# A change to a kernel

A Trainium2 kernel in raw Bass. Each change is traced through the code before it is run; then its result is given, and at the end why.

## The inputs

From the reference program:

~~~python
D_MODEL = 1024
BATCH = 1
SEQ = 512
DEPTH = 2
HEAD_DIM = 64
N_GROUPS = D_MODEL // HEAD_DIM
N_MEM_HEADS = 4
N_MIX_HEADS = N_GROUPS - N_MEM_HEADS
D_MIX = N_MIX_HEADS * HEAD_DIM
D_MEM = N_MEM_HEADS * HEAD_DIM
CHUNK = 128
Q_BLOCK = 128
N_MEM_TOKENS = 256
D_FF = 4 * D_MODEL
N_A_LAYERS = DEPTH - DEPTH // 2
N_B_LAYERS = DEPTH // 2
DN_ALPHA = (2 * DEPTH) ** 0.25
DN_BETA = (8 * DEPTH) ** -0.25
LN_EPS = 1e-5
kernel_name = "yoco_gmlp_fox_memory_hybrid"
_drawn_inputs = setup_inputs
def setup_inputs(seed: int = 0) -> dict:
    key = jax.random.key(seed)
    ks = jax.random.split(key, 20)
    f32 = jnp.float32
    d = D_MODEL
    nrm = lambda k, shp: jax.random.normal(k, shp, f32)
    x = nrm(ks[0], (BATCH, SEQ, d))
    mem = nrm(ks[1], (BATCH, N_MEM_TOKENS, d))
    a_w_in = nrm(ks[2], (N_A_LAYERS, d, 2 * D_MIX + D_MEM)) * d ** -0.5
    a_sgu_ln_g = 1.0 + 0.02 * nrm(ks[3], (N_A_LAYERS, D_MIX))
    a_sgu_ln_b = 0.02 * nrm(ks[4], (N_A_LAYERS, D_MIX))
    a_w_s = nrm(ks[5], (N_A_LAYERS, N_MIX_HEADS, CHUNK, CHUNK)) * (0.5 * CHUNK ** -0.5)
    a_b_s = 1.0 + 0.02 * nrm(ks[6], (N_A_LAYERS, N_MIX_HEADS, CHUNK))
    kv_wk = nrm(ks[7], (d, D_MIX)) * d ** -0.5
    kv_wv = nrm(ks[8], (d, D_MIX)) * d ** -0.5 * DN_BETA
    kv_wf = nrm(ks[9], (d, N_MIX_HEADS)) * d ** -0.5
    kv_w = jnp.concatenate([kv_wk, kv_wv, kv_wf], axis=-1)
    kv_b_f = jnp.linspace(1.0, 6.0, N_MIX_HEADS, dtype=f32) + 0.01 * nrm(ks[10], (N_MIX_HEADS,))
    b_w_q = nrm(ks[11], (N_B_LAYERS, d, D_MIX + D_MEM)) * d ** -0.5
    mk = nrm(ks[12], (DEPTH, d, D_MEM)) * d ** -0.5
    mv = nrm(ks[13], (DEPTH, d, D_MEM)) * d ** -0.5 * DN_BETA
    mem_w_kv = jnp.concatenate([mk, mv], axis=-1)
    w_o = nrm(ks[14], (DEPTH, D_MIX + D_MEM, d)) * (D_MIX + D_MEM) ** -0.5 * DN_BETA
    ln_g = 1.0 + 0.02 * nrm(ks[15], (DEPTH, 2, d))
    ln_b = 0.02 * nrm(ks[16], (DEPTH, 2, d))
    w_up = nrm(ks[17], (DEPTH, d, D_FF)) * d ** -0.5
    w_down = nrm(ks[18], (DEPTH, D_FF, d)) * D_FF ** -0.5 * DN_BETA
    return {"x": x, "mem": mem, "a_w_in": a_w_in, "a_sgu_ln_g": a_sgu_ln_g,
            "a_sgu_ln_b": a_sgu_ln_b, "a_w_s": a_w_s, "a_b_s": a_b_s,
            "kv_w": kv_w, "kv_b_f": kv_b_f, "b_w_q": b_w_q, "mem_w_kv": mem_w_kv,
            "w_o": w_o, "ln_g": ln_g, "ln_b": ln_b, "w_up": w_up, "w_down": w_down}
def setup_inputs(seed=0):
    import zlib
    import numpy as np
    out = dict(_drawn_inputs(seed))
    spreads = {}
    factors = {'mem': 4.469, 'a_sgu_ln_g': 28.711, 'a_sgu_ln_b': 29.714, 'a_b_s': 8.0, 'mem_w_kv': 3.627}
    for name, (base, spread) in spreads.items():
        noise = np.random.default_rng([zlib.crc32(name.encode()), seed]).standard_normal(out[name].shape)
        drawn = base * np.exp(spread * noise) if base else spread * noise
        out[name] = __import__('jax').numpy.asarray(drawn.astype(out[name].dtype))
    for name, factor in factors.items():
        out[name] = (out[name] * factor).astype(out[name].dtype)
    return out
~~~

## The kernel

This version passes the check below. Parts that the changes do not touch are left out, as marked.

~~~python
from contextlib import ExitStack
import concourse.bass as bass
from concourse import mybir
from concourse.alu_op_type import AluOpType as ALU
ACT = mybir.ActivationFunctionType
AX = mybir.AxisListType
F32 = mybir.dt.float32
F32R = mybir.dt.float32r
P = 128
HALF = P // 2
MASKED = -1.0e37
LN_EPS = 1e-5
class Pos:
    def __init__(self, base, trip=None, step=0):
        self.base, self.trip, self.step = base, trip, step
    def at(self, off=0, mul=1):
        n = self.base * mul + off
        return n if self.trip is None else self.trip * (self.step * mul) + n
    def half(self, off=0):
        n = (self.base + off) // 2
        return n if self.trip is None else self.trip * (self.step // 2) + n
    def plus(self, off):
        return Pos(self.base + off, self.trip, self.step)
    def times(self, mul, off=0):
        return Pos(self.base * mul + off, self.trip, self.step * mul)
    @property
    def slot(self):
        return self.base % 2
def wait(engine, semaphore, value):
    if not (isinstance(value, int) and value <= 0):
        engine.wait_ge(semaphore, value)
def trunk_kernel(nc, x, mem, a_w_in, a_sgu_ln_g, a_sgu_ln_b, a_w_s, a_b_s, kv_w, kv_b_f, b_w_q,
                 mem_w_kv, w_o, ln_g, ln_b, w_up, w_down, out):
    _, T, D = x.shape
    M = mem.shape[1]
    KT = D // P
    TT = T // P
    MT = M // P
    HEADS = a_w_s.shape[1]
    PAIRS = HEADS // 2
    DMIX = HEADS * HALF
    MEMPAIRS = (D - DMIX) // P
    FF = w_up.shape[2]
    FT = FF // P // 2
# ... lines 45 to 49 left out
    B_AV = G_AV = 4
    B_AQ = G_AQ = 10
    B_AU = G_AU = 12
    B_WO, G_WO = [18, 114], [18, 98]
    B_UP = [[28, 60], [122, 154]]
    G_UP = [[28, 52], [106, 130]]
    B_DN = [[44, 76], [138, 170]]
    G_DN = [[44, 68], [122, 146]]
# ... lines 58 to 64 stand in the diff
    H_STEP = [8, 13]
    Q_MEM, Q_AQ, Q_BQ, Q_FOX = [0, 4], 2, 6, 8
    ctx = ExitStack()
    with ctx:
        def psum(name):
            return ctx.enter_context(nc.psum_tensor(name, [P, 512], F32))
        def sem(name):
            return ctx.enter_context(nc.semaphore(name))
        base = [(nc.sbuf_base + 63) // 64 * 64]
        def put(name, shape, dtype, offset=None):
            size = 4
            for n in shape[1:]:
                size *= n
            if offset is None:
                offset = base[0]
                base[0] += (size + 63) // 64 * 64
            assert offset + size <= nc.sbuf_usable_end, (name, offset + size)
            return nc.alloc_sbuf_tensor_at(name, shape, dtype, offset=offset)
        K1 = 1024
        X0 = base[0]
        x_hi = put("x_hi", [P, KT, T], F32R)
        x_lo = put("x_lo", [P, KT, T], F32R)
        w_hi = put("w_hi", [P, 2, KT, P], F32R)
        w_lo = put("w_lo", [P, 2, KT, P], F32R)
        x32 = put("x32", [P, KT, T], F32)
# ... lines 90 to 97 left out
        ones_f = put("ones_f", [P, P], F32)
# ... lines 99 to 104 left out
        par = put("par", [P, 64], F32)
# ... lines 106 to 116 left out
        v_tmp = put("v_tmp", [P, 2, T], F32)
        probs = put("probs", [P, 2, T], F32)
        top = base[0]
        mix_hi = put("mix_hi", [P, KT, T], F32R, top)
        mix_lo = put("mix_lo", [P, KT, T], F32R, top + 16 * K1)
        qm_hi = put("qm_hi", [P, MEMPAIRS, T], F32R, top + 32 * K1)
        qm_lo = put("qm_lo", [P, MEMPAIRS, T], F32R, top + 36 * K1)
        A0 = top + 40 * K1
        u_t = put("u_t", [P, PAIRS, T], F32, A0)
        z_nat = put("z_nat", [P, TT, DMIX], F32, A0 + 12 * K1)
        pa_hi = put("pa_hi", [P, 2, MT, T], F32R, A0 + 24 * K1)
# ... lines 128 to 134 stand in the diff
        g_all = put("g_all", [P, DMIX], F32, A0 + 65 * K1)
        b_all = put("b_all", [P, DMIX], F32, A0 + 68 * K1)
        memt_hi = put("memt_hi", [P, KT, M], F32R, top)
        memt_lo = put("memt_lo", [P, KT, M], F32R, top + 8 * K1)
        mem_nat = put("mem_nat", [P, MT, D], F32, top + 16 * K1)
        ws_raw = put("ws_raw", [P, HEADS, P], F32, top + 24 * K1)
        x_nat = put("x_nat", [P, TT, D], F32, top + 30 * K1)
# ... lines 142 to 161 left out
        h_hi = put("h_hi", [P, FT, T], F32R, top)
        h_lo = put("h_lo", [P, FT, T], F32R, top + 32 * K1)
# ... lines 164 to 177 left out
        mem2_nat = put("mem2_nat", [P, MT, D], F32, L0 + 24 * K1)
# ... lines 179 to 191 left out
        proj = [psum("proj0"), psum("proj1")]
        sc = [psum("sc0"), psum("sc1")]
        tr = [psum("tr0"), psum("tr1")]
        pv = [psum("pv0"), psum("pv1")]
        w_landed = [sem("w_landed0"), sem("w_landed1")]
        w_hi_ready, w_split = sem("w_hi_ready"), sem("w_split")
        w_used = sem("w_used")
        proj_free = [sem("proj_free0"), sem("proj_free1")]
        qk_hi = sem("qk_hi")
        tr_done, tr_hi, tr_free = sem("tr_done"), sem("tr_hi"), sem("tr_free")
        x_split, x_hi_ready, x_ready = sem("x_split"), sem("x_hi_ready"), sem("x_ready")
        mem_landed, x_landed, ws_landed = sem("mem_landed"), sem("x_landed"), sem("ws_landed")
        par_landed, sgu_landed, wf_landed = sem("par_landed"), sem("sgu_landed"), sem("wf_landed")
        const_ready, const_r, ws_masked = sem("const_ready"), sem("const_r"), sem("ws_masked")
        pool_step = sem("pool_step")
        bn_step, zn_ready, zg_ready = sem("bn_step"), sem("zn_ready"), sem("zg_ready")
        zg_step = sem("zg_step")
        z_hi_ready, z_ready = sem("z_hi_ready"), sem("z_ready")
        sgu_done, sgu_added, sgu_gated = sem("sgu_done"), sem("sgu_added"), sem("sgu_gated")
        sgu_hi, sgu_ready = sem("sgu_hi"), sem("sgu_ready")
        sc_done, max_done, exp_done = sem("sc_done"), sem("max_done"), sem("exp_done")
        inv_done, probs_ready = sem("inv_done"), sem("probs_ready")
        pv_done, mix_hi_ready, mix_ready = sem("pv_done"), sem("mix_hi_ready"), sem("mix_ready")
# ... lines 215 to 222 left out
        stat_done, spread_ready, spread_done = sem("stat_done"), sem("spread_ready"), sem("spread_done")
        ln_step, ln_root = sem("ln_step"), sem("ln_root")
        bn_root, u_ready = sem("bn_root"), sem("u_ready")
        fin_scaled, fin_moved, fin_ready = sem("fin_scaled"), sem("fin_moved"), sem("fin_ready")
        y_counted, y_step, y_rooted = sem("y_counted"), sem("y_step"), sem("y_rooted")
        y_centred, y_scaled, y_gained = sem("y_centred"), sem("y_scaled"), sem("y_gained")
        y_done, y_last, y_stored = sem("y_done"), sem("y_last"), sem("y_stored")
        out_landed = sem("out_landed")
        block = ctx.enter_context(nc.Block())
        def x32_tile(j):
# ... lines 233 to 238 stand in the diff
            return s.times(8, H_STEP[s.base >= STEP_B] + u)
        def fox(s):
            return STEP_FOX <= s.base < STEP_LAST
        def step_kind(s):
            return s.plus(-STEP_FOX) if fox(s) else Pos({0: 0, 1: 1, STEP_B: 0, STEP_LAST: 1}[s.base])
# ... lines 244 to 306 left out
        def _(pe):
            def products(target, terms, start=True, stop=True):
                for n, (lhs, rhs) in enumerate(terms):
                    last = pe.matmul(target, lhs, rhs, start=start and n == 0,
                                     stop=stop and n == len(terms) - 1)
                return last
            def block_terms(b, k, hi, lo):
                return [(w_hi[:, b.slot, k], hi), (w_hi[:, b.slot, k], lo), (w_lo[:, b.slot, k], hi)]
            def project(b, g, hi, lo, columns=T, order=range(KT), ready=None, parts=(0, KT),
                        start=True, stop=True):
                bank = proj[g.slot]
                for n in range(*parts):
                    k = order[n]
                    if n == 0:
                        pe.wait_ge(w_split, b.at(1))
                        if start:
                            wait(pe, proj_free[g.slot], g.half())
                    if ready:
                        ready(n)
                    last = products(bank[:, 0:columns], block_terms(b, k, hi[:, k], lo[:, k]),
                                    start and n == 0, stop and n == KT - 1)
                if parts[1] == KT:
                    last.then_inc(w_used, 1)
            def transposes(t, pieces):
                wait(pe, tr_free, t.at(-1))
                at = 0
                for piece in pieces:
                    rows, n = piece.shape[0], piece.shape[-1]
                    last = pe.transpose(tr[t.slot][0:n, at:at + rows], piece, ident[0:rows, 0:rows])
# ... lines 336 to 342 stand in the diff
                if c == 0:
                    pe.wait_ge(tr_free, T_MEM[layer] + 4)
                project(Pos(B_MEM[layer][c]), Pos(G_MEM[layer][c]), mem_hi[layer], mem_lo[layer], M, parts=parts)
            def memory_values(layer):
                for c in range(2, 4):
                    g = Pos(G_MEM[layer][c])
                    pe.wait_ge(proj_free[g.slot], g.half(2))
                transposes(Pos(T_MV[layer]), [v_tmp[:, c, m * P:(m + 1) * P] for m in range(MT) for c in range(2)])
# ... lines 351 to 400 left out
            def pair_step(s, b=None, g=None, values=None, extra=None):
# ... lines 402 to 416 left out
                turn(s, 7)
                filler(9)
# ... lines 419 to 430 stand in the diff
                    if layer:
                        pe.wait_ge(mix_ready, 2 * (STEP_B + n) + 2)
                    elif n < 2:
                        pe.wait_ge(mix_ready, 2 * n + 2)
                    else:
                        pe.wait_ge(sgu_ready, 2 * (n - 1))
# ... lines 437 to 444 stand in the diff
                        memory_transposes(1, j - 2)
# ... lines 446 to 465 stand in the diff
                    products(sc[q][:, :], [(ones_f[:, :], spread[:, q])]).then_inc(spread_done, 1)
            def turn_result(j, g):
                pe.wait_ge(proj_free[g.slot], g.half(2))
                transposes(j.plus(T_OUT), [y_in[:, j.slot, t * P:(t + 1) * P] for t in range(TT)])
# ... lines 470 to 481 stand in the diff
                    b, g = B_DN[layer][half], G_DN[layer][half]
                    h0 = (2 * layer + half) * FT
                    def down(b, g, ready=False):
                        for c in range(2):
                            project(b.plus(c), g, h_hi[:, c * KT:(c + 1) * KT], h_lo[:, c * KT:(c + 1) * KT],
                                    ready=(lambda n: pe.wait_ge(h_ready, h0 + c * KT + n + 1)) if ready else None,
                                    start=c == 0, stop=c == 1)
                    if half and layer:
# ... lines 490 to 492 left out
                        with pe.Fori(0, KT // 2 - 1) as i:
                            for j in range(2, 4):
                                down(Pos(b + 2 * j, i, 4), Pos(g + j, i, 2))
                                turn_result(Pos(j - 1, i, 2), Pos(g + j - 1, i, 2))
                        turn_result(Pos(KT - 1), Pos(g + KT - 1))
                        continue
                    for j in range(2):
# ... lines 500 to 508 stand in the diff
                    pe.wait_ge(z_ready, j + 1)
                    both = slice(2 * j, 2 * j + 2)
                    for c in range(2):
                        wait(pe, sgu_added, 2 * (j - 1) + c + 1)
                        for n in range(2):
                            zh, zl = z_hi[:, j % 2, 2 * c + n], z_lo[:, j % 2, 2 * c + n]
                            last = products(sc[c][:, n * 2 * P:(n + 1) * 2 * P],
# ... lines 516 to 532 left out
            def cumulate():
# ... lines 534 to 536 left out
                for t in range(TT):
                    span = tri_r[:, 0:T - t * P]
                    last = products(pv[1][:, t * P:T], [(lf_hi[:, t], span), (lf_lo[:, t], span)],
                                    t == 0, t == TT - 1)
                last.then_inc(cum_done, 1)
            pe.wait_ge(const_ready, 1)
            for n in range(4):
# ... lines 544 to 566 stand in the diff
                pe.wait_ge(proj_free[c], (G_AQ + c) // 2 + 1)
            for s in range(2):
                pair_step(Pos(STEP_A + s), Pos(B_AU + 3 * s), Pos(G_AU + 3 * s))
            spatial_gate()
# ... lines 571 to 588 stand in the diff
            turn_forget_gate()
            pair_step(Pos(STEP_B), Pos(B_FOX), Pos(G_FOX), values=Pos(0))
            cumulate()
            with pe.Fori(0, 2) as i:
# ... lines 593 to 595 left out
            pair_step(Pos(7), Pos(B_FOX + 15), Pos(G_FOX + 15), values=Pos(5))
            pair_step(Pos(8), extra={3: (0, 0), 5: (1, 0), 6: (0, 1), 8: (1, 1), 9: (0, 2)})
            pair_step(Pos(STEP_LAST), extra={0: (1, 2), 2: (0, 3), 4: (1, 3), 6: (0, 4), 8: (0, 5)})
# ... lines 599 to 605 stand in the diff
        def _(act):
            def prepare(b):
                if b.trip is None and b.base >= B_DN[1][1] + 2 * KT:
                    return
                act.wait_ge(w_landed[b.slot], b.half(2) * 16)
                wait(act, w_used, b.at(-1))
                act.copy(w_hi[:, b.slot], w_raw[:, b.slot]).then_inc(w_hi_ready, 1)
            def turned_hi(t, target, source=None):
                act.wait_ge(tr_done, t.at(1))
                act.copy(target, tr[t.slot][:, :] if source is None else source).then_inc(tr_hi, 1)
# ... lines 616 to 618 left out
            def plain(b, g, target, function=ACT.Copy):
                act.wait_ge(w_used, b.at(1))
                act.activation(target, proj[g.slot][:, 0:target.shape[-1]], function).then_inc(proj_free[g.slot], 1)
            def memory_hi(layer, n):
                turned_hi(Pos(T_MEM[layer] + n), mem_hi[layer][:, 2 * n:2 * n + 2],
                          tr[(T_MEM[layer] + n) % 2][:, :].rearrange("p (k m) -> p k m", k=2))
            def memory_projection(layer, c):
                b, g = Pos(B_MEM[layer][c]), Pos(G_MEM[layer][c])
                if c < 2:
                    projected(b, g, mk_hi[:, c, :])
                else:
                    plain(b, g, v_tmp[:, c - 2, 0:M])
            def memory_values(layer):
                turned_hi(Pos(T_MV[layer]), mv_hi[:, :, :], tr[T_MV[layer] % 2][:, :].rearrange("p (m c) -> p m c", m=MT))
# ... lines 633 to 674 left out
            def squares(n, j, g):
                if j.base < 2:
                    act.wait_ge(shifted, 2 * n + j.base + 1)
                else:
                    act.wait_ge(proj_free[g.slot], g.half(2))
                    wait(act, sq_added, j.at((KT - 1) * n - 1))
                act.activation(square[:, j.slot, :], x32_tile(j), ACT.Square).then_inc(sq_ready, 1)
            def shift_source(n, g):
                act.wait_ge(proj_free[g % 2], g // 2 + 1)
                act.copy(shift_in[:, :], x32[:, 0]).then_inc(shift_ready, 1)
            def root(n):
                act.wait_ge(ln_step, 5 * n + 3)
                act.activation(ln_sqrt[:, :], ln_var[:, :], ACT.Sqrt, bias=eps[:, 0:1]).then_inc(ln_root, 1)
# ... lines 688 to 697 stand in the diff
                    .then_inc(tr_free, 1)
            def feed_forward(layer):
                for half in range(2):
# ... lines 701 to 761 left out
            def out_projection(layer):
                g = G_WO[layer]
                for j in range(KT):
# ... lines 765 to 770 left out
                        squares(2 * layer, Pos(1), Pos(g + 1))
                    if j > 1:
# ... lines 773 to 780 stand in the diff
            act.dma_start(g_all[:, :], a_sgu_ln_g.broadcast_to([P, DMIX])).then_inc(sgu_landed, 16)
            act.dma_start(b_all[:, :], a_sgu_ln_b.broadcast_to([P, DMIX])).then_inc(sgu_landed, 16)
            for head in range(2):
                own = a_b_s.rearrange("a (j e) t -> a e j t", e=2)[:, head].broadcast_to([HALF, PAIRS, P])
# ... lines 785 to 833 stand in the diff
            prepare(Pos(27))
            root(0)
            memory_projection(1, 0)
            prepare(Pos(28))
            finish(0, range(2))
            memory_projection(1, 1)
# ... lines 840 to 880 left out
        def _(dve):
            def rest(target, whole, hi):
                return dve.tensor_tensor(target, whole, hi.bitcast(F32), ALU.subtract)
            def prepare(b):
                if b.trip is None and b.base >= B_DN[1][1] + 2 * KT:
                    return
                dve.wait_ge(w_hi_ready, b.at(1))
                rest(w_lo[:, b.slot], w_raw[:, b.slot], w_hi[:, b.slot]).then_inc(w_split, 1)
# ... lines 889 to 899 left out
            def memory_lo(layer, n):
                pair = slice(2 * n, 2 * n + 2)
                turned_lo(Pos(T_MEM[layer] + n), Pos(H_MEM[layer] + n), mem_lo[layer][:, pair], mem_hi[layer][:, pair],
                          tr[(T_MEM[layer] + n) % 2][:, :].rearrange("p (k m) -> p k m", k=2))
            def memory_keys(layer, c):
                projected(Pos(G_MEM[layer][c]), Pos(Q_MEM[layer] + c), mk_lo[:, c, :], mk_hi[:, c, :])
            def memory_values(layer):
                turned_lo(Pos(T_MV[layer]), Pos(H_MV[layer]), mv_lo[:, :, :], mv_hi[:, :, :],
                          tr[T_MV[layer] % 2][:, :].rearrange("p (m c) -> p m c", m=MT))
# ... lines 909 to 1000 left out
            def moments(n):
# ... lines 1002 to 1012 left out
                dve.tensor_tensor(ln_move[:, :], ln_mean[:, :], ln_rstd[:, :], ALU.mult).then_inc(ln_step, 1)
                square_of = ident[:, :].rearrange("p (a c) -> p a c", a=1).broadcast_to([P, TT, P])
                for q, column in enumerate((ln_rstd, ln_move)):
                    if q:
                        dve.wait_ge(ln_step, 5 * n + 5)
                    dve.tensor_tensor(spread[:, q], square_of,
# ... lines 1019 to 1030 stand in the diff
                    last = dve.bn_stats(y_stats[:, t, bass.ds(j.at(), 1), :].rearrange("p a s -> p (a s)"),
                                        y_nat[:, t, bass.ds(j.at(0, P), P)])
                last.then_inc(y_counted, 1)
# ... lines 1034 to 1093 left out
            def out_projection(layer):
                b, g, n = B_WO[layer], G_WO[layer], 2 * layer
                for j in range(KT):
# ... lines 1097 to 1104 left out
                        shifted_residual(n, Pos(b + j), Pos(g + j), Pos(j))
                    if layer == 0 and 2 <= j < 6:
# ... lines 1107 to 1171 stand in the diff
            memory_keys(1, 0)
            prepare(Pos(28))
# ... lines 1174 to 1243 left out
            for n, (t, c) in enumerate(parts):
                if n + 1 < len(parts):
                    centre(*parts[n + 1])
                part = slice(c * D // 2, (c + 1) * D // 2)
                dve.wait_ge(y_centred, n + 1)
                dve.scalar_tensor_tensor(out=y_nat[:, t, part], in0=y_nat[:, t, part], scalar=y_rstd[:, t:t + 1],
                                         in1=b_out[:, part], op0=ALU.mult, op1=ALU.add).then_inc(y_done, 1)
        @block.gpsimd
        def _(pool):
            steps = [0]
            def behind(instruction):
# ... lines 1255 to 1260 stand in the diff
                               pattern=[[-1, P]], channel_multiplier=1).then_inc(const_ready, 1)
            behind(pool.memset(causal[:, :], 0.0))
            pool.affine_select(out=causal[:, :], in_=causal[:, :], compare_op=ALU.is_ge, fill=MASKED, base=0,
                               pattern=[[-1, P]], channel_multiplier=1).then_inc(const_ready, 1)
# ... lines 1265 to 1270 stand in the diff
            behind(pool.memset(head_rows[:, :], 0.0))
            for n, row in enumerate((0, 32, 65, 97)):
                last = pool.affine_select(out=head_rows[:, :], in_=head_rows[:, :], compare_op=ALU.not_equal, fill=1.0,
                                          base=-row, pattern=[[-2, PAIRS]], channel_multiplier=1)
                if n < 3:
                    behind(last)
            last.then_inc(const_ready, 1)
# ... lines 1278 to 1282 left out
            for n in range(TT):
                pool.wait_ge(zn_ready, n + 1)
                pool.tensor_tensor(z_nat[:, n], z_nat[:, n], g_all[:, :], ALU.mult).then_inc(zg_step, 1)
                pool.wait_ge(zg_step, n + 1)
                pool.tensor_tensor(z_nat[:, n], z_nat[:, n], b_all[:, :], ALU.add).then_inc(zg_ready, 1)
            for j in range(PAIRS):
# ... lines 1289 to 1295 stand in the diff
                if j.base < 2 and j.trip is None:
                    pool.wait_ge(shifted, 2 * n + j.base + 1)
                else:
                    pool.wait_ge(proj_free[g.slot], g.half(2))
                for source, added, sums in ((x32_tile(j), sum_added, total), (square[:, j.slot, :], sq_added, total_sq)):
# ... lines 1301 to 1304 left out
                    else:
                        wait(pool, added, j.at(own))
                        pool.tensor_tensor(sums[:, :], sums[:, :], source, ALU.add).then_inc(added, 1)
            def layer_norm(n):
# ... lines 1309 to 1311 left out
                with pool.Fori(0, 2) as i:
                    for j in range(2, 4):
# ... lines 1314 to 1321 stand in the diff
            for c in range(2):
                part = slice(c * D // 2, (c + 1) * D // 2)
                own = y_nat[:, TT - 1, part]
                pool.wait_ge(y_scaled, c + 1)
                pool.tensor_tensor(own, own, g_out[:, part], ALU.mult).then_inc(y_gained, 1)
                pool.wait_ge(y_gained, c + 1)
                pool.tensor_tensor(own, own, b_out[:, part], ALU.add).then_inc(y_last, 1)
# ... lines 1329 to 1344 left out
~~~

## The check

Each version is built for the chip and then run in the instruction-level simulator with its race detector on. The run must end, and the outputs must be finite and agree with the reference within bounds. A version can fail by a data race, a semaphore race, a deadlock, NaN or inf, wrong values, a read of memory that it has not written, or a refusal by the build. The simulator fills memory that was never written with NaN and refuses most reads of bytes that still belong to an earlier tile.

## Change 1, to the kernel above

~~~diff
--- before.py
+++ after.py
@@ -58,7 +58,7 @@
     B_BQ, G_BQ = 94, 78
     B_FOX, G_FOX = 96, 80
     STEP_A, STEP_B, STEP_FOX, STEP_LAST = 0, 2, 3, 9
-    T_MEM, T_MV, T_PAR, T_WS, T_X, T_AV = [0, 39], [4, 43], 5, 6, 9, 17
+    T_MEM, T_X, T_MV, T_AV, T_PAR, T_WS = [0, 39], 4, [12, 43], 13, 19, 20
     T_STEP = [23, 28]
     T_OUT = 108
     H_MEM, H_MV, H_WS = [0, 24], [4, 28], 5
@@ -128,7 +128,7 @@
         pa_lo = put("pa_lo", [P, 2, MT, T], F32R, A0 + 32 * K1)
         z_hi = put("z_hi", [P, 2, TT, P], F32R, A0 + 40 * K1)
         z_lo = put("z_lo", [P, 2, TT, P], F32R, A0 + 44 * K1)
-        gated = put("gated", [P, 2, 2 * P], F32, A0 + 48 * K1)
+        gate_even = put("gate_even", [P, 2, 2 * P], F32, A0 + 48 * K1)
         ws_hi = put("ws_hi", [P, HEADS, P], F32R, A0 + 50 * K1)
         ws_lo = put("ws_lo", [P, HEADS, P], F32R, A0 + 56 * K1)
         bs_all = put("bs_all", [P, PAIRS, P], F32, A0 + 62 * K1)
@@ -233,6 +233,8 @@
             if j.trip is None:
                 return x32[:, j.base, :]
             return x32[:, bass.ds(j.at(), 1), :].rearrange("p a t -> p (a t)")
+        def gated(j, c):
+            return v_tmp[:, c, 0:2 * P] if j % 2 else gate_even[:, c]
         def tr_index(s, u):
             return s.times(8, T_STEP[s.base >= STEP_B] + u)
         def hi_index(s, u):
@@ -336,7 +338,7 @@
                     at += rows
                 last.then_inc(tr_done, 1)
             def memory_transposes(layer, n):
-                pe.wait_ge(mem_landed, 16 * (layer + 1))
+                pe.wait_ge(mem_landed, 16 * (n // 2 + 1) if layer == 0 else 48)
                 transposes(Pos(T_MEM[layer] + n), [mem_in[layer][:, m, k * P:(k + 1) * P]
                                                    for k in (2 * n, 2 * n + 1) for m in range(MT)])
             def memory_projection(layer, c, parts=(0, KT)):
@@ -419,12 +421,21 @@
                 attend(s, 1)
                 if values is not None:
                     turn_values(s, values)
-            def project_two(b, g, hi, lo, ready):
-                for n in range(KT + 3):
-                    if n < KT:
-                        project(b, g, hi, lo, ready=ready, parts=(n, n + 1))
-                    if n >= 3:
-                        project(b.plus(1), g.plus(1), hi, lo, parts=(n - 3, n - 2))
+            def project_two(b, g, n0):
+                pe.wait_ge(w_split, b.at(1))
+                wait(pe, proj_free[g.slot], g.half())
+                bank, slot = proj[g.slot], b.slot
+                for k in range(KT + 3):
+                    if k < KT:
+                        pe.wait_ge(x_hi_ready, n0 + k + 1)
+                        products(bank[:, :], [(w_hi[:, slot, k], x_hi[:, k]), (w_lo[:, slot, k], x_hi[:, k])], k == 0, False)
+                    if 0 < k <= KT:
+                        pe.wait_ge(x_ready, n0 + k)
+                        last = products(bank[:, :], [(w_hi[:, slot, k - 1], x_lo[:, k - 1])], False, k == KT)
+                        if k == KT:
+                            last.then_inc(w_used, 1)
+                    if k >= 3:
+                        project(b.plus(1), g.plus(1), x_hi, x_lo, parts=(k - 3, k - 2))
             out_order = [[6, 7, 0, 1, 2, 3, 4, 5], [6, 0, 1, 2, 3, 4, 5, 7]]
             def out_start(layer, c, n):
                 def ready(n):
@@ -437,8 +448,14 @@
                 project(Pos(B_WO[layer] + c), Pos(G_WO[layer] + c), mix_hi, mix_lo, order=out_order[layer],
                         ready=ready, parts=(n, n + 1))
             def out_projection(layer):
+                b, g = Pos(B_WO[layer]), Pos(G_WO[layer])
                 for j in range(2, KT):
-                    project(Pos(B_WO[layer] + j), Pos(G_WO[layer] + j), mix_hi, mix_lo, order=out_order[layer])
+                    if j == KT - 1:
+                        project(b.plus(j), g.plus(j), mix_hi, mix_lo, order=out_order[layer], parts=(0, 6))
+                        layer_sums(2 * layer, g.base + j, True)
+                        project(b.plus(j), g.plus(j), mix_hi, mix_lo, order=out_order[layer], parts=(6, KT))
+                    else:
+                        project(b.plus(j), g.plus(j), mix_hi, mix_lo, order=out_order[layer])
                     if j == 2:
                         shift_sum(2 * layer)
                     if layer == 0 and j < 6:
@@ -446,20 +463,20 @@
             def shift_sum(n):
                 pe.wait_ge(shift_ready, n + 1)
                 products(sc[0][:, :], [(ones_r[:, :], shift_in[:, :])]).then_inc(shift_done, 1)
-            def layer_sums(n, g):
+            def layer_sums(n, g, early):
                 for bank, added, sums, done, count, last_tile in (
                         (sc[0], sum_added, total, proj_free[g % 2], g // 2 + 1, x32[:, KT - 1]),
                         (sc[1], sq_added, total_sq, sq_ready, KT * (n + 1), square[:, 1])):
-                    for part in (sums, last_tile):
-                        if part is sums:
-                            pe.wait_ge(added, (KT - 1) * (n + 1))
-                        else:
-                            pe.wait_ge(done, count)
-                        for t in range(TT):
-                            last = pe.matmul(bank[:, t:t + 1], part[:, t * P:(t + 1) * P], ones_f[:, 0:1],
-                                             start=part is sums and t == 0, stop=part is last_tile,
-                                             skip_group_check=True)
-                    last.then_inc(stat_done, 1)
+                    if early:
+                        pe.wait_ge(added, (KT - 1) * (n + 1))
+                    else:
+                        pe.wait_ge(done, count)
+                    part = sums if early else last_tile
+                    for t in range(TT):
+                        last = pe.matmul(bank[:, t:t + 1], part[:, t * P:(t + 1) * P], ones_f[:, 0:1],
+                                         start=early and t == 0, stop=not early, skip_group_check=True)
+                    if not early:
+                        last.then_inc(stat_done, 1)
             def layer_spread(n):
                 for q in range(2):
                     pe.wait_ge(spread_ready, 2 * n + q + 1)
@@ -470,12 +487,11 @@
             def feed_forward(layer):
                 for half in range(2):
                     b, g = Pos(B_UP[layer][half]), Pos(G_UP[layer][half])
-                    first = KT * (2 * layer + 1)
                     if half:
                         for c in range(2):
                             project(b.plus(c), g.plus(c), x_hi, x_lo)
                     else:
-                        project_two(b, g, x_hi, x_lo, ready=lambda n: pe.wait_ge(x_ready, first + n + 1))
+                        project_two(b, g, KT * (2 * layer + 1))
                     with pe.Fori(0, FT // 2 - 1) as i:
                         for c in range(2, 4):
                             project(Pos(b.base + c, i, 2), Pos(g.base + c, i, 2), x_hi, x_lo)
@@ -500,9 +516,15 @@
                         down(Pos(b + 2 * j), Pos(g + j), j == 0)
                     if half:
                         shift_sum(2 * layer + 1)
-                    with pe.Fori(0, KT // 2 - 1) as i:
+                    with pe.Fori(0, KT // 2 - 1 - half) as i:
                         for j in range(2):
                             down(Pos(b + 4 + 2 * j, i, 4), Pos(g + 2 + j, i, 2))
+                    if half:
+                        j = KT - 1
+                        down(Pos(b + 2 * j - 2), Pos(g + j - 1))
+                        project(Pos(b + 2 * j), Pos(g + j), h_hi[:, 0:KT], h_lo[:, 0:KT], stop=False)
+                        layer_sums(2 * layer + 1, g + j, True)
+                        project(Pos(b + 2 * j + 1), Pos(g + j), h_hi[:, KT:2 * KT], h_lo[:, KT:2 * KT], start=False)
             def spatial_gate():
                 pe.wait_ge(exp_done, 16)
                 for j in range(PAIRS):
@@ -544,23 +566,23 @@
                 memory_transposes(0, n)
             for c in range(4):
                 memory_projection(0, c)
+                for k in (2 * c, 2 * c + 1):
+                    pe.wait_ge(x_landed, 16 * (k // 4 + 1))
+                    transposes(Pos(T_X + k), [x_nat[:, t, k * P:(k + 1) * P] for t in range(TT)])
             memory_values(0)
+            pe.wait_ge(x_ready, KT)
+            with pe.Fori(0, PAIRS // 2) as i:
+                for c in range(2):
+                    project(Pos(B_AV + c, i, 2), Pos(G_AV + c, i, 2), x_hi, x_lo)
+                for c in range(2):
+                    g = Pos(G_AV + c, i, 2)
+                    pe.wait_ge(proj_free[g.slot], g.half(2))
+                    transposes(Pos(T_AV + c, i, 2), [v_tmp[:, g.slot, t * P:(t + 1) * P] for t in range(TT)])
             pe.wait_ge(par_landed, 32)
             transposes(Pos(T_PAR), [par_raw[:, :]])
             pe.wait_ge(ws_masked, 1)
             for n in range(3):
                 transposes(Pos(T_WS + n), [ws_raw[:, h] for h in range(4 * n, 4 * n + 4)])
-            pe.wait_ge(x_landed, 16)
-            for k in range(KT):
-                transposes(Pos(T_X + k), [x_nat[:, t, k * P:(k + 1) * P] for t in range(TT)])
-            pe.wait_ge(x_ready, KT)
-            with pe.Fori(0, PAIRS // 2) as i:
-                for c in range(2):
-                    project(Pos(B_AV + c, i, 2), Pos(G_AV + c, i, 2), x_hi, x_lo)
-                for c in range(2):
-                    g = Pos(G_AV + c, i, 2)
-                    pe.wait_ge(proj_free[g.slot], g.half(2))
-                    transposes(Pos(T_AV + c, i, 2), [v_tmp[:, g.slot, t * P:(t + 1) * P] for t in range(TT)])
             for c in range(MEMPAIRS):
                 project(Pos(B_AQ + c), Pos(G_AQ + c), x_hi, x_lo)
             for c in range(MEMPAIRS):
@@ -571,18 +593,18 @@
             for c, n in ((0, 6), (1, 4), (0, 7), (1, 5), (1, 6), (1, 7)):
                 out_start(0, c, n)
             out_projection(0)
-            layer_sums(0, G_WO[0] + KT - 1)
+            layer_sums(0, G_WO[0] + KT - 1, False)
             memory_projection(1, 0)
             layer_spread(0)
             memory_projection(1, 1)
             feed_forward(0)
             memory_projection(1, 2, (0, 4))
-            layer_sums(1, G_DN[0][1] + KT - 1)
+            layer_sums(1, G_DN[0][1] + KT - 1, False)
             memory_projection(1, 2, (4, KT))
             layer_spread(1)
             memory_projection(1, 3)
             memory_values(1)
-            project_two(Pos(B_BQ), Pos(G_BQ), x_hi, x_lo, ready=lambda n: pe.wait_ge(x_ready, 2 * KT + n + 1))
+            project_two(Pos(B_BQ), Pos(G_BQ), 2 * KT)
             forget_gate()
             for c in range(MEMPAIRS):
                 pe.wait_ge(proj_free[c], (G_BQ + c) // 2 + 1)
@@ -599,7 +621,7 @@
             for c, n in ((0, 6), (0, 7), (1, 4), (1, 5), (1, 6), (1, 7)):
                 out_start(1, c, n)
             out_projection(1)
-            layer_sums(2, G_WO[1] + KT - 1)
+            layer_sums(2, G_WO[1] + KT - 1, False)
             layer_spread(2)
             feed_forward(1)
         @block.scalar
@@ -688,10 +710,10 @@
             def finish(n, tiles):
                 for k in tiles:
                     act.wait_ge(fin_moved, KT * n + k + 1)
-                    act.activation(x32[:, k], x32[:, k], ACT.Identity, bias=par[:, 32 + KT * n + k:33 + KT * n + k],
-                                   scale=par[:, KT * n + k:KT * n + k + 1]).then_inc(fin_ready, 1)
-                    act.wait_ge(fin_ready, KT * n + k + 1)
-                    act.copy(x_hi[:, k], x32[:, k]).then_inc(x_hi_ready, 1)
+                    gain = dict(bias=par[:, 32 + KT * n + k:33 + KT * n + k], scale=par[:, KT * n + k:KT * n + k + 1])
+                    act.activation(x_hi[:, k], x32[:, k], ACT.Identity, **gain).then_inc(x_hi_ready, 1)
+                    act.wait_ge(x_hi_ready, KT * (n + 1) + k + 1)
+                    act.activation(x32[:, k], x32[:, k], ACT.Identity, **gain).then_inc(fin_ready, 1)
             def turned_result(j):
                 act.wait_ge(tr_done, j.at(T_OUT + 1))
                 act.copy(y_nat[:, :, bass.ds(j.at(0, P), P)], tr[j.slot][:, :].rearrange("p (t c) -> p t c", t=TT))\
@@ -773,8 +795,12 @@
                         squares(2 * layer, Pos(j), Pos(g + j))
                     if layer == 0 and 2 <= j < 6:
                         memory_hi(1, j - 2)
-            act.dma_start(mem_nat[:, :, :], mem[0].rearrange("(m p) d -> p m d", p=P)).then_inc(mem_landed, 16)
-            act.dma_start(x_nat[:, :, :], x[0].rearrange("(t p) d -> p t d", p=P)).then_inc(x_landed, 16)
+            for c in range(2):
+                half = slice(c * D // 2, (c + 1) * D // 2)
+                act.dma_start(mem_nat[:, :, half], mem[0].rearrange("(m p) d -> p m d", p=P)[:, :, half]).then_inc(mem_landed, 16)
+            for c in range(2):
+                half = slice(c * D // 2, (c + 1) * D // 2)
+                act.dma_start(x_nat[:, :, half], x[0].rearrange("(t p) d -> p t d", p=P)[:, :, half]).then_inc(x_landed, 16)
             act.dma_start(par_raw[0:32, :], ln_g.rearrange("l i (k p) -> (l i k) p", p=P)).then_inc(par_landed, 16)
             act.dma_start(par_raw[32:64, :], ln_b.rearrange("l i (k p) -> (l i k) p", p=P)).then_inc(par_landed, 16)
             act.dma_start(ws_raw[:, :, :], a_w_s[0].rearrange("h t s -> t h s")).then_inc(ws_landed, 16)
@@ -785,49 +811,54 @@
                 act.dma_start(bs_all[head * HALF:(head + 1) * HALF, :, :], own).then_inc(sgu_landed, 16)
             act.dma_start(wf_raw[:, :, :], kv_w[:, 2 * DMIX:].rearrange("(k p) n -> p k n", p=P)).then_inc(wf_landed, 16)
             act.dma_start(bf_row[:, :], kv_b_f.rearrange("(a n) -> a n", a=1).broadcast_to([P, HEADS])).then_inc(wf_landed, 16)
+            memory_hi(0, 0)
+            memory_hi(0, 1)
+            prepare(Pos(0))
+            memory_hi(0, 2)
+            memory_hi(0, 3)
+            for c in range(4):
+                prepare(Pos(c + 1))
+                memory_projection(0, c)
+                for k in (2 * c, 2 * c + 1):
+                    act.wait_ge(tr_free, T_X + k + 1)
+                    act.copy(x_hi[:, k], x32[:, k]).then_inc(x_hi_ready, 1)
+            memory_values(0)
+            with act.Fori(0, PAIRS // 2) as i:
+                for c in range(2):
+                    b, g = Pos(B_AV + c, i, 2), Pos(G_AV + c, i, 2)
+                    prepare(b.plus(1))
+                    plain(b, g, v_tmp[:, g.slot, :], ACT.Gelu_apprx_tanh)
             act.wait_ge(const_ready, 3)
             act.copy(ident_r[:, :], ident[:, :])
             act.copy(causal_r[:, :], causal[:, :])
             act.copy(tri_r[:, :], tri_f[:, :]).then_inc(const_r, 1)
-            prepare(Pos(0))
-            for n in range(4):
-                memory_hi(0, n)
-            for c in range(4):
-                prepare(Pos(c + 1))
-                memory_projection(0, c)
-            memory_values(0)
             for n in range(3):
                 turned_hi(Pos(T_WS + n), ws_hi[:, 4 * n:4 * n + 4], tr[(T_WS + n) % 2][:, :].rearrange("p (h t) -> p h t", h=4))
-            for k in range(KT):
-                act.wait_ge(tr_free, T_X + k + 1)
-                act.copy(x_hi[:, k], x32[:, k]).then_inc(x_hi_ready, 1)
-            with act.Fori(0, PAIRS // 2) as i:
-                for c in range(2):
-                    b, g = Pos(B_AV + c, i, 2), Pos(G_AV + c, i, 2)
-                    prepare(b.plus(1))
-                    plain(b, g, v_tmp[:, g.slot, :], ACT.Gelu_apprx_tanh)
             for c in range(MEMPAIRS):
                 prepare(Pos(B_AQ + c + 1))
                 projected(Pos(B_AQ + c), Pos(G_AQ + c), qm_hi[:, c, :], SCALE)
             act.wait_ge(bn_step, 3 * TT)
             act.activation(sgu_root[:, :], sgu_mv[:, :, 1], ACT.Sqrt, bias=eps[:, 0:1]).then_inc(bn_root, 1)
-            for s in range(2):
-                pair_step(Pos(STEP_A + s), Pos(B_AU + 3 * s), Pos(G_AU + 3 * s))
+            pair_step(Pos(STEP_A), Pos(B_AU), Pos(G_AU))
             act.wait_ge(zg_ready, TT)
+            for j in range(2):
+                act.copy(z_hi[:, j % 2], z_nat[:, :, j * P:(j + 1) * P]).then_inc(z_hi_ready, 1)
+            pair_step(Pos(STEP_A + 1), Pos(B_AU + 3), Pos(G_AU + 3))
             for j in range(PAIRS + 1):
-                if j == 0:
+                if j == 2:
                     prepare(Pos(B_WO[0] + 1))
                 if j < PAIRS:
-                    wait(act, sgu_done, 2 * (j - 1))
-                    act.copy(z_hi[:, j % 2], z_nat[:, :, j * P:(j + 1) * P]).then_inc(z_hi_ready, 1)
                     if j == 0:
                         for g in (G_WO[0] - 2, G_WO[0] - 1):
                             act.wait_ge(proj_free[g % 2], g // 2 + 1)
                     act.activation(u_t[:, j, :], u_t[:, j, :], ACT.Gelu_apprx_tanh).then_inc(u_ready, 1)
+                if 0 < j < PAIRS - 1:
+                    act.wait_ge(sgu_done, 2 * j)
+                    act.copy(z_hi[:, (j + 1) % 2], z_nat[:, :, (j + 1) * P:(j + 2) * P]).then_inc(z_hi_ready, 1)
                 for c in range(2):
                     if j:
                         act.wait_ge(sgu_gated, 2 * (j - 1) + c + 1)
-                        act.copy(mix_hi[:, j - 1, c * 2 * P:(c + 1) * 2 * P], gated[:, c]).then_inc(sgu_hi, 1)
+                        act.copy(mix_hi[:, j - 1, c * 2 * P:(c + 1) * 2 * P], gated(j - 1, c)).then_inc(sgu_hi, 1)
             act.wait_ge(sgu_ready, 2 * PAIRS)
             act.dma_start(mem2_nat[:, :, :], mem[0].rearrange("(m p) d -> p m d", p=P)).then_inc(mem_landed, 16)
             out_projection(0)
@@ -1019,12 +1050,17 @@
                                       column[:, :].rearrange("p (t a) -> p t a", a=1).broadcast_to([P, TT, P]),
                                       ALU.mult).then_inc(spread_ready, 1)
             def finish(n, tiles):
-                for k in tiles:
-                    dve.wait_ge(spread_done, 2 * n + 1)
-                    dve.tensor_tensor(x32[:, k], x32[:, k], sc[0][:, :], ALU.mult).then_inc(fin_scaled, 1)
+                def move(k):
                     dve.wait_ge(spread_done, 2 * n + 2)
                     dve.wait_ge(fin_scaled, KT * n + k + 1)
                     dve.tensor_tensor(x32[:, k], x32[:, k], sc[1][:, :], ALU.subtract).then_inc(fin_moved, 1)
+                dve.wait_ge(spread_done, 2 * n + 1)
+                for k in tiles:
+                    dve.tensor_tensor(x32[:, k], x32[:, k], sc[0][:, :], ALU.mult).then_inc(fin_scaled, 1)
+                    if k - 2 >= tiles[0]:
+                        move(k - 2)
+                for k in tiles[-2:]:
+                    move(k)
             def result_stats(j):
                 dve.wait_ge(tr_free, j.at(T_OUT + 1))
                 for t in range(TT):
@@ -1107,65 +1143,67 @@
                         memory_lo(1, j - 2)
             dve.memset(ones_f[:, :], 1.0).then_inc(const_r, 1)
             dve.memset(ones_r[:, :].bitcast(F32), 1.0).then_inc(const_r, 1)
+            memory_lo(0, 0)
+            memory_lo(0, 1)
             prepare(Pos(0))
-            for n in range(4):
-                memory_lo(0, n)
+            memory_lo(0, 2)
+            memory_lo(0, 3)
             for c in range(4):
                 prepare(Pos(c + 1))
                 if c < 2:
                     memory_keys(0, c)
+                for k in (2 * c, 2 * c + 1):
+                    dve.wait_ge(tr_done, T_X + k + 1)
+                    dve.tensor_copy(x32[:, k], tr[(T_X + k) % 2][:, :]).then_inc(tr_free, 1)
             memory_values(0)
+            with dve.Fori(0, PAIRS // 2) as i:
+                for c in range(2):
+                    prepare(Pos(B_AV + c + 1, i, 2))
+                for c in range(2):
+                    t = Pos(T_AV + c, i, 2)
+                    dve.wait_ge(tr_done, t.at(1))
+                    dve.tensor_copy(z_nat[:, :, bass.ds(i * (2 * P) + c * P, P)],
+                                    tr[t.slot][:, :].rearrange("p (t c) -> p t c", t=TT)).then_inc(tr_free, 1)
             dve.wait_ge(tr_done, T_PAR + 1)
             dve.tensor_copy(par[:, :], tr[T_PAR % 2][:, 0:64]).then_inc(tr_free, 1)
             for n in range(3):
                 four = slice(4 * n, 4 * n + 4)
                 turned_lo(Pos(T_WS + n), Pos(H_WS + n), ws_lo[:, four], ws_hi[:, four],
                           tr[(T_WS + n) % 2][:, :].rearrange("p (h t) -> p h t", h=4))
-            for k in range(KT + 1):
-                if k < KT:
-                    dve.wait_ge(tr_done, T_X + k + 1)
-                    dve.tensor_copy(x32[:, k], tr[(T_X + k) % 2][:, :]).then_inc(tr_free, 1)
-                if k:
-                    dve.wait_ge(x_hi_ready, k)
-                    rest(x_lo[:, k - 1], x32[:, k - 1], x_hi[:, k - 1]).then_inc(x_ready, 1)
-            with dve.Fori(0, PAIRS // 2) as i:
-                for c in range(2):
-                    prepare(Pos(B_AV + c + 1, i, 2))
-                for c in range(2):
-                    t = Pos(T_AV + c, i, 2)
-                    dve.wait_ge(tr_done, t.at(1))
-                    dve.tensor_copy(z_nat[:, :, bass.ds(i * (2 * P) + c * P, P)],
-                                    tr[t.slot][:, :].rearrange("p (t c) -> p t c", t=TT)).then_inc(tr_free, 1)
             for c in range(MEMPAIRS):
                 prepare(Pos(B_AQ + c + 1))
                 projected(Pos(G_AQ + c), Pos(Q_AQ + c), qm_lo[:, c, :], qm_hi[:, c, :], SCALE)
                 gate_stats(2 * c)
                 gate_stats(2 * c + 1)
-            for s in range(2):
-                pair_step(Pos(STEP_A + s), Pos(B_AU + 3 * s), Pos(G_AU + 3 * s))
+            def gate_lo(j):
+                dve.wait_ge(z_hi_ready, j + 1)
+                rest(z_lo[:, j % 2], z_nat[:, :, j * P:(j + 1) * P], z_hi[:, j % 2]).then_inc(z_ready, 1)
+            pair_step(Pos(STEP_A), Pos(B_AU), Pos(G_AU))
+            gate_lo(0)
+            gate_lo(1)
+            pair_step(Pos(STEP_A + 1), Pos(B_AU + 3), Pos(G_AU + 3))
             dve.wait_ge(sgu_landed, 64)
             for j in range(PAIRS + 1):
-                if j == 0:
+                if j == 2:
                     prepare(Pos(B_WO[0] + 1))
-                if j < PAIRS:
-                    dve.wait_ge(z_hi_ready, j + 1)
-                    rest(z_lo[:, j % 2], z_nat[:, :, j * P:(j + 1) * P], z_hi[:, j % 2]).then_inc(z_ready, 1)
+                for c in range(2):
+                    if j == PAIRS:
+                        break
+                    dve.wait_ge(sgu_done, 2 * j + c + 1)
+                    wait(dve, sgu_ready, 2 * (j - 2) + c + 1)
+                    mixed = sc[c][:, :].rearrange("p (n h t) -> p n h t", n=2, h=2)
+                    for head in range(2):
+                        rows = slice(head * HALF, (head + 1) * HALF)
+                        last = dve.tensor_tensor(gated(j, c)[rows].rearrange("p (n t) -> p n t", n=2), mixed[rows, :, head],
+                                                 bs_all[rows, j:j + 1, :].broadcast_to([HALF, 2, P]), ALU.add)
+                    last.then_inc(sgu_added, 1)
+                if 0 < j < PAIRS - 1:
+                    gate_lo(j + 1)
                 for c in range(2):
                     if j:
                         cols = slice(c * 2 * P, (c + 1) * 2 * P)
                         dve.wait_ge(sgu_hi, 2 * (j - 1) + c + 1)
-                        rest(mix_lo[:, j - 1, cols], gated[:, c], mix_hi[:, j - 1, cols]).then_inc(sgu_ready, 1)
-                for c in range(2):
-                    if j == PAIRS:
-                        break
-                    dve.wait_ge(sgu_done, 2 * j + c + 1)
-                    wait(dve, sgu_ready, 2 * (j - 1) + c + 1)
-                    mixed = sc[c][:, :].rearrange("p (n h t) -> p n h t", n=2, h=2)
-                    for head in range(2):
-                        rows = slice(head * HALF, (head + 1) * HALF)
-                        last = dve.tensor_tensor(gated[rows, c].rearrange("p (n t) -> p n t", n=2), mixed[rows, :, head],
-                                                 bs_all[rows, j:j + 1, :].broadcast_to([HALF, 2, P]), ALU.add)
-                    last.then_inc(sgu_added, 1)
+                        rest(mix_lo[:, j - 1, cols], gated(j - 1, c), mix_hi[:, j - 1, cols]).then_inc(sgu_ready, 1)
             out_projection(0)
             prepare(Pos(27))
             moments(0)
@@ -1255,6 +1293,11 @@
                 steps[0] += 1
                 instruction.then_inc(pool_step, 1)
                 pool.wait_ge(pool_step, steps[0])
+            def trunk_lo(n, k):
+                pool.wait_ge(x_hi_ready, KT * n + k + 1)
+                if n:
+                    pool.wait_ge(fin_ready, KT * (n - 1) + k + 1)
+                pool.tensor_tensor(x_lo[:, k], x32[:, k], x_hi[:, k].bitcast(F32), ALU.subtract).then_inc(x_ready, 1)
             pool.memset(eps[:, :], LN_EPS)
             behind(pool.memset(ident[:, :], 0.0))
             pool.affine_select(out=ident[:, :], in_=ident[:, :], compare_op=ALU.not_equal, fill=1.0, base=0,
@@ -1265,6 +1308,8 @@
             behind(pool.memset(tri_f[:, :], 1.0))
             pool.affine_select(out=tri_f[:, :], in_=tri_f[:, :], compare_op=ALU.is_ge, fill=0.0, base=0,
                                pattern=[[1, T]], channel_multiplier=-1).then_inc(const_ready, 1)
+            for k in range(KT):
+                trunk_lo(0, k)
             pool.wait_ge(ws_landed, 16)
             pool.affine_select(out=ws_raw[:, :, :], in_=ws_raw[:, :, :], compare_op=ALU.is_ge, fill=0.0, base=0,
                                pattern=[[0, HEADS], [-1, P]], channel_multiplier=1).then_inc(ws_masked, 1)
@@ -1289,7 +1334,7 @@
                 for c in range(2):
                     pool.wait_ge(sgu_added, 2 * j + c + 1)
                     pool.wait_ge(u_ready, j + 1)
-                    pool.tensor_tensor(gated[:, c], gated[:, c], u_t[:, j, c * 2 * P:(c + 1) * 2 * P], ALU.mult)\
+                    pool.tensor_tensor(gated(j, c), gated(j, c), u_t[:, j, c * 2 * P:(c + 1) * 2 * P], ALU.mult)\
                         .then_inc(sgu_gated, 1)
             def add_tile(n, j, g, first=False):
                 own = (KT - 1) * n
@@ -1314,8 +1359,7 @@
                         add_tile(n, Pos(j, i, 2), Pos(g + j, i, 2))
                 add_tile(n, Pos(6), Pos(g + 6))
                 for k in range(KT):
-                    pool.wait_ge(x_hi_ready, KT * (n + 1) + k + 1)
-                    pool.tensor_tensor(x_lo[:, k], x32[:, k], x_hi[:, k].bitcast(F32), ALU.subtract).then_inc(x_ready, 1)
+                    trunk_lo(n + 1, k)
             for n in range(3):
                 layer_norm(n)
             pool.wait_ge(out_landed, 32)
~~~

### Trace

1. The diff in order.
   - T_ constants: renumbered transposes, banks `tr[0..1]`.
   - `gated` becomes `gate_even` plus the function `gated(j, c)`, with odd j in `v_tmp`.
   - `memory_transposes`: waits on `mem_landed` at 16 or 32 for layer 0, 48 for layer 1.
   - `project_two`: split into x_hi and x_lo terms on `x_hi_ready`, `x_ready`.
   - `out_projection`, `layer_sums`, `feed_forward`: early statistics into `sc[0]`, `sc[1]`.
   - PE prologue: x transposes moved between memory projections; PAR and WS after AV.
   - ACT `finish`: x_hi before x32. ACT loads: mem and x split into two DMAs each. ACT prologue and gate loop reordered.
   - DVE `finish` pipelined; DVE prologue and gate loop reordered.
   - Pool: `trunk_lo`, also for n=0; `gated(j, c)`.

2. Transpose numbers. PE issues mem 0..3, x 4..11, MV 12, AV 13..18, PAR 19, WS 20..22, and `T_STEP` starts at 23. DVE frees them in the same order. `tr_hi` runs mem 1..4, MV 5, WS 6..8, matching `H_MV` 4 and `H_WS` 5. Each number is used once, and the count closes.

3. Could the interleaved prologue lock? T4 waits `tr_free` 3, given by `memory_lo(0, 2)`. Projection 0 waits `tr_free` 4 and `w_split` 1. T6 waits 5, given by the copy of x tile 0, whose own wait is `tr_done` 5. ACT's `prepare(Pos(c + 1))` needs `w_used` c, already given. For x tile 7, ACT waits `tr_free` 12, and Pool's `trunk_lo(0, 7)` waits `x_hi_ready` 8; PE then sees `x_ready` 8. No cycle appears.

4. Is `v_tmp` reused safely in AV? Its values are read by T12, and ACT's `memory_values` waits `tr_done` 13 before AV writes. On the next AV trip, `plain` waits `w_used` of a project that PE issues after the transposes; the Trainium skill says matmuls start and complete in program order. That closes it. The bytes of `ws_raw`, top+24K to 30K, are outside z_nat (top+52K to 64K); aliases in lines left out cannot be judged.

5. `gated(j, c)`. For j=2, DVE waits `sgu_ready` 2*0+c+1, so tile 0's residual, the last reader of `gate_even`, is done. For j=1 the wait is nonpositive; `v_tmp` was last read by AV transposes long before `sgu_done` 3. At the end ACT waits `sgu_ready` 12 before memory projections rewrite `v_tmp`. For z, ACT at j=1 waits `sgu_done` 2, so gate 0 has read `z_hi[0]`, then writes tile 2 there. At j=4 it waits 8 and writes tile 5. DVE follows by `z_hi_ready`, having itself passed `sgu_done` 2j+2.
   ACT now needs `zg_ready` 4 before step 1; where DVE raises `zn_ready` is left out. The `B_WO[0] + 1` preparation moves to j=2; the PE lines that first use that block are left out as well. Neither gives a printed failure.

6. `project_two`, first use n0=8: k=0 waits `x_hi_ready` 9, two terms with the start flag; k=1 waits `x_ready` 9 and adds x_lo[0]; k=3 also starts block b+1, whose x_lo[0] is ready; k=8 closes b with x_lo[7] at 16; k=10 closes b+1. The other uses have n0=16 and 24, matching the production counts.

7. `finish`. ACT writes x_hi[k] from x32[k], waits `x_hi_ready` KT*(n+1)+k+1, rewrites x32, then raises `fin_ready`. Pool waits both before subtracting, so it reads the new x32. In DVE, `range(2)` scales 0,1 then moves 0,1; `range(2, 8)` moves 2..5 inside the loop and 6,7 after. Every `fin_scaled` threshold has been passed.

8. Early sums. Does PE overwrite `sc[0]` while tile 7's residual still needs the shift? In `out_projection` the earlier order also wrote `sc[0]` after waiting only `sum_added` 7*(n+1), with no later wait added by the rest of tile 7's project. The ordering into DVE is therefore unchanged there: the `w_split` and `proj_free` waits already stand at the start of that project. Tile 6's square and addition need only tile 6's projection. `start` at t=0 clears the bank once, and the late terms accumulate. In feed-forward half 1: tiles 0,1, two trips for 2..5, `down` at b+12 for 6, then b+14 and b+15 for 7. Each block is used once.

9. Split loads. ACT issues
   `mem_nat[:, :, half]` twice, each `.then_inc(mem_landed, 16)`, back to back with no wait between. PE then does `pe.wait_ge(mem_landed, 16 * (n // 2 + 1) if layer == 0 else 48)`. For n=0 the threshold is 16, while both DMAs are outstanding and their sum is 32. Can the second DMA's increments help meet 16? The Trainium skill's page on DMA says a DMA runs on up to 16 engines that finish independently, that completion is not FIFO per issuing engine, and that two DMAs in flight sharing one semaphore let such a threshold pass before the first has fully landed. With 128 partitions k is 16, so for example twelve increments of the first and four of the second make 16.
   Nothing on ACT orders the two, so transposes 0 and 1 may read unlanded columns 0..511. The question stays open against the code.

10. The same holds for x: two DMAs raise `x_landed` by 16 each, and PE waits `16 * (k // 4 + 1)`, so 16 for k=0..3 with both possibly in flight. Before the change a single DMA of each reached 16. Two other multi-DMA waits printed use full totals: `par_landed` 32 and DVE's `sgu_landed` 64. The thresholds 32 and 48 here are full totals and are sound. The 48 covers `mem2_nat`, issued only after `sgu_ready` 12.

11. Weighing: numbering, reuse of buffers, early sums and x_lo close on printed lines; the two hidden places in step 5 remain unknown. The intermediate waits at 16 on `mem_landed` and `x_landed` are the one fault on printed lines: each can be met by different increments, and the first is met at the very first transpose. A detector that takes two DMAs of one queue as unordered should report a semaphore race there. If it orders them by queue, the version would likely pass.

Verdict before the run: it fails with a semaphore race (chance of passing: 32 in 100).

### Result

The version failed with a semaphore race.

~~~text
SemaphoreRace: PE (I-562) waits for semaphore $114 mem_landed >= 16, which can be met by Activation (I-4758) (incremented it to 16) and also by Activation (I-4759) (incremented it to 32): on hardware the wait may pass after either.
~~~

## Trying a fix

Step 9 found this fault: PE's `mem_landed >= 16` can be met by either `mem_nat` half, I-4758 or I-4759, which ACT issues with no wait between. Step 10 names the same slip on `x_landed`. Each first half needs a semaphore of its own.

~~~diff
--- before.py
+++ after.py
@@ -202,4 +202,5 @@
         x_split, x_hi_ready, x_ready = sem("x_split"), sem("x_hi_ready"), sem("x_ready")
         mem_landed, x_landed, ws_landed = sem("mem_landed"), sem("x_landed"), sem("ws_landed")
+        mem_first, x_first = sem("mem_first"), sem("x_first")
         par_landed, sgu_landed, wf_landed = sem("par_landed"), sem("sgu_landed"), sem("wf_landed")
         const_ready, const_r, ws_masked = sem("const_ready"), sem("const_r"), sem("ws_masked")
@@ -339,5 +340,8 @@
                 last.then_inc(tr_done, 1)
             def memory_transposes(layer, n):
-                pe.wait_ge(mem_landed, 16 * (n // 2 + 1) if layer == 0 else 48)
+                if layer == 0 and n < 2:
+                    pe.wait_ge(mem_first, 16)
+                else:
+                    pe.wait_ge(mem_landed, 16 * (layer + 1))
                 transposes(Pos(T_MEM[layer] + n), [mem_in[layer][:, m, k * P:(k + 1) * P]
                                                    for k in (2 * n, 2 * n + 1) for m in range(MT)])
@@ -568,5 +572,5 @@
                 memory_projection(0, c)
                 for k in (2 * c, 2 * c + 1):
-                    pe.wait_ge(x_landed, 16 * (k // 4 + 1))
+                    pe.wait_ge((x_first, x_landed)[k // 4], 16)
                     transposes(Pos(T_X + k), [x_nat[:, t, k * P:(k + 1) * P] for t in range(TT)])
             memory_values(0)
@@ -798,8 +802,10 @@
             for c in range(2):
                 half = slice(c * D // 2, (c + 1) * D // 2)
-                act.dma_start(mem_nat[:, :, half], mem[0].rearrange("(m p) d -> p m d", p=P)[:, :, half]).then_inc(mem_landed, 16)
+                act.dma_start(mem_nat[:, :, half], mem[0].rearrange("(m p) d -> p m d", p=P)[:, :, half])\
+                    .then_inc((mem_first, mem_landed)[c], 16)
             for c in range(2):
                 half = slice(c * D // 2, (c + 1) * D // 2)
-                act.dma_start(x_nat[:, :, half], x[0].rearrange("(t p) d -> p t d", p=P)[:, :, half]).then_inc(x_landed, 16)
+                act.dma_start(x_nat[:, :, half], x[0].rearrange("(t p) d -> p t d", p=P)[:, :, half])\
+                    .then_inc((x_first, x_landed)[c], 16)
             act.dma_start(par_raw[0:32, :], ln_g.rearrange("l i (k p) -> (l i k) p", p=P)).then_inc(par_landed, 16)
             act.dma_start(par_raw[32:64, :], ln_b.rearrange("l i (k p) -> (l i k) p", p=P)).then_inc(par_landed, 16)
~~~

Each threshold of 16 now counts exactly one load. `mem_landed` reaches 16 by the second half and 32 by `mem2_nat`, which is issued after `sgu_ready` 12 and so after PE's wait at 16. Two more semaphores should fit. The risks are a left-out wait on the old totals and a second fault in the reordered gate or early sums that the first one hid; the printed orderings there close, so passing is likelier. Chance of passing: 73 in 100.

The patched version read memory that it had not written, or went out of bounds.

~~~text
RuntimeError: Attempt to read data for sbuf tensor tri_f_104 (id: 61) accessed memory that's potentially conflicting with
  - z_nat_88 (line 82, 
~~~

### A second try, on top of the first

The first try's fault is gone: no semaphore race is reported, and one that it hid now shows. The message says a read of `tri_f` meets bytes that conflict with `z_nat`. On printed lines Pool writes `tri_f`, and the reader is ACT's `act.copy(tri_r[:, :], tri_f[:, :])`, which the change moved behind the AV loop. During that loop DVE copies T13 to T18 into `z_nat`, so `tri_f` likely lies in its bytes. The copy must precede the loop: ACT's later `proj_free` increments then order it before DVE's writes. `par_raw` was also moved behind AV and likely shares such scratch, its place being left out. Its transpose goes back before AV, so `T_PAR` is 13 and `T_AV` 14; `ws_raw` is printed outside `z_nat` and stays.

~~~diff
--- before.py
+++ after.py
@@ -59,5 +59,5 @@
     B_FOX, G_FOX = 96, 80
     STEP_A, STEP_B, STEP_FOX, STEP_LAST = 0, 2, 3, 9
-    T_MEM, T_X, T_MV, T_AV, T_PAR, T_WS = [0, 39], 4, [12, 43], 13, 19, 20
+    T_MEM, T_X, T_MV, T_PAR, T_AV, T_WS = [0, 39], 4, [12, 43], 13, 14, 20
     T_STEP = [23, 28]
     T_OUT = 108
@@ -575,4 +575,6 @@
                     transposes(Pos(T_X + k), [x_nat[:, t, k * P:(k + 1) * P] for t in range(TT)])
             memory_values(0)
+            pe.wait_ge(par_landed, 32)
+            transposes(Pos(T_PAR), [par_raw[:, :]])
             pe.wait_ge(x_ready, KT)
             with pe.Fori(0, PAIRS // 2) as i:
@@ -583,6 +585,4 @@
                     pe.wait_ge(proj_free[g.slot], g.half(2))
                     transposes(Pos(T_AV + c, i, 2), [v_tmp[:, g.slot, t * P:(t + 1) * P] for t in range(TT)])
-            pe.wait_ge(par_landed, 32)
-            transposes(Pos(T_PAR), [par_raw[:, :]])
             pe.wait_ge(ws_masked, 1)
             for n in range(3):
@@ -830,13 +830,13 @@
                     act.copy(x_hi[:, k], x32[:, k]).then_inc(x_hi_ready, 1)
             memory_values(0)
-            with act.Fori(0, PAIRS // 2) as i:
-                for c in range(2):
-                    b, g = Pos(B_AV + c, i, 2), Pos(G_AV + c, i, 2)
-                    prepare(b.plus(1))
-                    plain(b, g, v_tmp[:, g.slot, :], ACT.Gelu_apprx_tanh)
             act.wait_ge(const_ready, 3)
             act.copy(ident_r[:, :], ident[:, :])
             act.copy(causal_r[:, :], causal[:, :])
             act.copy(tri_r[:, :], tri_f[:, :]).then_inc(const_r, 1)
+            with act.Fori(0, PAIRS // 2) as i:
+                for c in range(2):
+                    b, g = Pos(B_AV + c, i, 2), Pos(G_AV + c, i, 2)
+                    prepare(b.plus(1))
+                    plain(b, g, v_tmp[:, g.slot, :], ACT.Gelu_apprx_tanh)
             for n in range(3):
                 turned_hi(Pos(T_WS + n), ws_hi[:, 4 * n:4 * n + 4], tr[(T_WS + n) % 2][:, :].rearrange("p (h t) -> p h t", h=4))
@@ -1163,4 +1163,6 @@
                     dve.tensor_copy(x32[:, k], tr[(T_X + k) % 2][:, :]).then_inc(tr_free, 1)
             memory_values(0)
+            dve.wait_ge(tr_done, T_PAR + 1)
+            dve.tensor_copy(par[:, :], tr[T_PAR % 2][:, 0:64]).then_inc(tr_free, 1)
             with dve.Fori(0, PAIRS // 2) as i:
                 for c in range(2):
@@ -1171,6 +1173,4 @@
                     dve.tensor_copy(z_nat[:, :, bass.ds(i * (2 * P) + c * P, P)],
                                     tr[t.slot][:, :].rearrange("p (t c) -> p t c", t=TT)).then_inc(tr_free, 1)
-            dve.wait_ge(tr_done, T_PAR + 1)
-            dve.tensor_copy(par[:, :], tr[T_PAR % 2][:, 0:64]).then_inc(tr_free, 1)
             for n in range(3):
                 four = slice(4 * n, 4 * n + 4)
~~~

`tri_f` and `par_raw` are now read before DVE first writes `z_nat`. The transposes still close: MV 12, PAR 13, AV 14 to 19, WS 20 to 22, in the same order on PE and DVE. ACT's wait for `const_ready` 3 is met before Pool's first `trunk_lo`, so no cycle arises. Other left-out overlays, and a fault in the gate loop or the early sums that the run has not yet reached, remain possible, yet passing is likelier. Chance of passing: 72 in 100.

The patched version passed the check.

The run confirms that both reported faults are gone; it was not made on a chip. The patch cures them: each early wait counts one load, and `tri_f` is read before `z_nat` is filled. It gives up the change's placing of the constant copies and the `par_raw` transpose behind AV. That `par_raw` shares those bytes is a guess at left-out lines. Placing `tri_f` outside `z_nat` is another possible mend.

## Why change 1 failed

The rule for the loads comes from the message, and the Trainium skill's page on DMA states the same: each engine posts its own +1, and two DMAs in flight on one semaphore let an intermediate threshold pass early. Before the change one DMA stood behind each early threshold: `mem_landed` 16 for layer 0, and 32 only after the later `mem2_nat` load.

The second fault has another rule. What a tile holds must be read for the last time before another tile laid over its bytes is next written. Before the change ACT copied `tri_f` into `tri_r` at the head of its prologue, ahead of the AV loop, so the later tile never met a pending read. The message names the two tiles but not the reader, and the line that places `tri_f` is left out: that ACT's late copy is the read it refused is inferred from the printed lines, and the passing run agrees with it.

On a chip the failing version could give wrong values: transposes of columns 0 to 511 could read bytes that have not landed, and the page records stale reads of this kind on trn2. The late copy would take whatever the AV loop had left in the shared bytes.

The trace in hindsight. The forecast was right, and by the right cause. Step 9 decided it, and it holds. Step 10 holds too: it found the same pattern on `x_landed`, which the message does not name and which the patched version also removes.

The result settles the doubt in step 11, "If it orders them by queue, the version would likely pass": the detector does not so order these two. Even with them ordered, the version would not have passed, for the read of `tri_f` stood behind the race.

Step 4 came nearest to that second fault with "aliases in lines left out cannot be judged", but step 11 then listed reuse of buffers among the points that close and counted only step 5's two places as unknown. Those two, `zn_ready` and the first use of `B_WO[0] + 1`, stay in the patched version as the change made them, so a simulator pass covers them, not a chip.

To carry over. When one DMA is split into several that share a semaphore, check every wait below the total of all DMAs that may be in flight together: an intermediate multiple of 16 does not say which of them landed. When a read is moved later, check also what is written over its bytes in the meantime; if the tile's place is not shown, count that as an open risk.
